# A change to a kernel

A Trainium2 kernel in raw Bass. Each change is traced through the code before it is run; then its result is given, and at the end why.

## The inputs

From the reference program:

~~~python
D_MODEL = 1024
BATCH = 1
SEQ = 256
DEPTH = 2
GRID_W = 64
CTX_LEN = 256
N_MIXERS = 2
N_HEADS = 16
N_KV_HEADS = 4
HEAD_DIM = D_MODEL // N_HEADS
GROUP = N_HEADS // N_KV_HEADS
Q_DIM = N_HEADS * HEAD_DIM
KV_DIM = N_KV_HEADS * HEAD_DIM
WINDOW = 128
BLOCK = 128
ROPE_THETA = 10000.0
ROPE_QUARTER = HEAD_DIM // 4
CONV_WIDTH = 3
D_FF = 2816
N_MOD = 9
RMS_EPS = 1e-6
NEG_INF = -1e30
HALF_STEP = 0.5
DEPTH_2 = 1
HEAD_DIM_2 = 64
ROPE_DIM = HEAD_DIM_2 // 4
ROPE_THETA_2 = 500000.0
NORM_EPS = 1e-6
ATTN_SCALE = HEAD_DIM_2 ** -0.5
NSA_HEADS = 8
NSA_GROUPS = 2
NSA_REP = NSA_HEADS // NSA_GROUPS
CMP_LEN = 32
CMP_STRIDE = 16
CMP_HIDDEN = 256
SEL_BLOCK = 64
SEL_TOPN = 8
WINDOW_2 = 512
WIN_QBLOCK = 128
NSA_QCHUNK = 64
MOBA_HEADS = 8
MOBA_BLOCK = 256
MOBA_TOPK = 3
MOBA_QCHUNK = 16
PAD_MULT = 256
D_FF_2 = ((-(-8 * D_MODEL // 3)) + 255) // 256 * 256
PLE_DIM = 256
IN_COLS = sum(IN_SPLITS)
IN_CUTS = tuple(int(c) for c in np.cumsum(IN_SPLITS)[:-1])
def setup_inputs(seed=0):
    out = dict(first_inputs(seed))
    for name, value in second_inputs(seed + 1).items():
        if name != "x":
            out[name + "_2"] = value
    return out
def setup_inputs(seed=0):
    import zlib
    import numpy as np
    out = dict(_drawn_inputs(seed))
    spreads = {}
    factors = {'attn_sink': 8.0,
     'nsa_q_gain_2': 7.18,
     'nsa_kc_gain_2': 8.0,
     'nsa_ks_gain_2': 8.0,
     'nsa_kw_gain_2': 8.0,
     'nsa_pe_k_2': 8.0,
     'nsa_pe_v_2': 3.951,
     'moba_q_gain_2': 7.178,
     'moba_k_gain_2': 8.0,
     'g_ple_2': 3.98}
    for name, (base, spread) in spreads.items():
        noise = np.random.default_rng([zlib.crc32(name.encode()), seed]).standard_normal(out[name].shape)
        drawn = base * np.exp(spread * noise) if base else spread * noise
        out[name] = __import__('jax').numpy.asarray(drawn.astype(out[name].dtype))
    for name, factor in factors.items():
        out[name] = (out[name] * factor).astype(out[name].dtype)
    return out
~~~

## The kernel

This version passes the check below. Parts that the changes do not touch are left out, as marked.

~~~python
from contextlib import ExitStack
import concourse.bass as bass
from concourse import mybir
F32 = mybir.dt.float32
F32R = mybir.dt.float32r
I32 = mybir.dt.int32
ALU = mybir.AluOpType
ACT = mybir.ActivationFunctionType
ENG = mybir.EngineType
P = 128
D = 1024
NC = D // P
S = 256
T2 = 2 * S
D_FF = 2816
FFN_HALVES = (12, 10)
assert sum(FFN_HALVES) * P == D_FF
N_MOD = 9
HD = 64
EPS = 1e-6
CREDIT = 2
UNIT = 2048
NEG = -1e30
TWO_PI_HI = 6.28125
TWO_PI_MID = 0.0019350051879882812
TWO_PI_LO = 3.019916050561733e-07
PI_SAFE = 3.1415925
class Count:
    def __init__(self, nc, name):
        self.sem = nc.alloc_semaphore(name)
        self.n = 0
    def inc(self, ins, by=1):
        ins.then_inc(self.sem, by)
        self.n += by
        return self.n
def wait(eng, count, value=None):
    value = count.n if value is None else value
    if not isinstance(value, int) or value > 0:
        eng.wait_ge(count.sem, value)
def build(nc, t, out, vec_at):
    pe, dve, act, sp, pool = nc.tensor, nc.vector, nc.scalar, nc.sync, nc.gpsimd
    mem = ExitStack()
    def sb(name, shape, dt=F32, stack=None):
        return (stack or mem).enter_context(nc.sbuf_tensor(name, list(shape), dt))
# ... lines 45 to 47 left out
    swap2 = sb("swap2", [P, P])
    ident, ones, head_ones, swap1 = (mats[:, j, :] for j in range(4))
# ... lines 50 to 53 left out
    gate_tmp = sb("gate_tmp", [P, 2, T2])
    prod = sb("prod", [P, 2, T2])
    sq = sb("sq", [P, 2, T2])
# ... lines 57 to 61 left out
    ps_g = mem.enter_context(nc.psum_tensor("ps_g", [P, 4, 512], F32))
    ps_s = mem.enter_context(nc.psum_tensor("ps_s", [P, 4, 512], F32))
    def vec(name, j=0, n=1):
        a = vec_at[name] + j
        return vecs[:, a:a + n]
    loaded = [Count(nc, f"loaded{j}") for j in range(2)]
    split_hi = Count(nc, "split_hi")
    split_lo = Count(nc, "split_lo")
    unit_done = Count(nc, "unit_done")
    evac = Count(nc, "evac")
# ... lines 72 to 74 left out
    consts_in = Count(nc, "consts_in")
    v_ = Count(nc, "vector_steps")
    a_ = Count(nc, "scalar_steps")
    p_ = Count(nc, "tensor_steps")
    g_ = Count(nc, "pool_steps")
    mod_loaded = [Count(nc, f"mod_loaded{j}") for j in range(2)]
    mod_done = Count(nc, "mod_done")
    mod_kept = Count(nc, "mod_kept")
# ... lines 83 to 86 left out
    def V(ins):
        return v_.inc(ins)
    def A(ins):
        return a_.inc(ins)
    def PEs(ins):
        return p_.inc(ins)
# ... lines 93 to 106 left out
    class Phase:
        def __init__(self, w, n_units, elems, pe_unit, empty, finish=None, pool=None, mods=False):
# ... lines 109 to 135 left out
        def split(self, ul, slot):
            u = self.u0 + ul
            half = self.elems // 2
            wait(act, loaded[slot], (u - slot) * 8 + 16)
            wait(act, unit_done, u - 1)
            for n in range(2):
                cols = slice(n * half, (n + 1) * half)
                act.activation(w_hi[slot][:, cols], w_raw[slot][:, cols], ACT.Copy).then_inc(split_hi.sem, 1)
            for n in range(2):
                cols = slice(n * half, (n + 1) * half)
                wait(dve, split_hi, 2 * u + n + 1)
                dve.tensor_tensor(w_lo[slot][:, cols], w_raw[slot][:, cols], w_hi[slot][:, cols].bitcast(F32),
                                  ALU.subtract).then_inc(split_lo.sem, 1)
        def multiply(self):
            g0 = N_FIRST + mod_kept.n
            def body(i, ready=None):
                for j in range(self.slots):
                    u = self.u0 + 2 * i + j
                    wait(pe, split_lo, 2 * u + 2)
                    wait(pe, evac, CREDIT + u - 1)
                    self.pe_unit(2 * i + j, j, ready if j == 0 else None).then_inc(unit_done.sem, 1)
                    if self.mods:
                        mod_sum(g0 + 2 * i + j, 1 - j)
            body(0, self.ready)
# ... lines 160 to 169 stand in the diff
                if self.finish is not None:
# ... lines 171 to 177 stand in the diff
                        slot_work(2 * i + j, j, self, 2 * i + 2 + j)
            split_hi.n = split_lo.n = 2 * (self.u0 + self.n)
# ... lines 180 to 186 stand in the diff
                        for j in range(2):
                            self.pool(2 * i + j, j)
                else:
                    for j in range(self.slots):
                        self.pool(j, j)
                sq_made.n += self.n
                sq_added.n += self.n
            evac.n = CREDIT + self.u0 + self.n
# ... lines 195 to 200 stand in the diff
    N_FIRST = 2 * NC + 1
# ... lines 202 to 207 stand in the diff
    mod_sb = sb("mod_sb", [P, N_MODS, 2])
    cond = sb("cond", [P, NC, 2])
    b_mod = vecs[:, vec_at["b_mod"]:vec_at["b_mod"] + 2 * N_MODS].rearrange("p (m s) -> p m s", s=2)
    def mod_load(g, slot):
        if isinstance(g, int) and g == N_FIRST + 1:
            wait(sp, v_, first_mods)
        wait(sp, mod_step, STEPS * (g - N_FIRST - 1))
        sp.dma_start(mod_raw[slot][:], t["w_mod"][g]).then_inc(mod_loaded[slot].sem, 16)
# ... lines 216 to 230 left out
    def mod_products(g, slot):
        wait(dve, mod_loaded[slot], (g - N_FIRST - 1 - slot) * 8 + 16)
        wait(dve, mod_done, SUMMED + g - N_FIRST - 1)
        accumulate(slot, mod_raw[slot][:], mod_step, STEPS * (g - N_FIRST))
    def mod_sum(g, slot):
        wait(pe, mod_step, STEPS * (g - N_FIRST + 1))
        wait(pe, mod_kept, g - N_FIRST - 1)
        partition_sum(2 + slot, 0, slot).then_inc(mod_done.sem, 1)
    def mod_keep(g, slot):
        wait(dve, mod_done, SUMMED + g - N_FIRST + 1)
        dve.tensor_tensor(mod_sb[:, g, :], ps_s[:, 2 + slot, 0:2], b_mod[:, g, :], ALU.add).then_inc(mod_kept.sem, 1)
# ... lines 242 to 251 left out
        ready = []
# ... lines 253 to 273 left out
    ring = [gate_tmp[:, 0, :], gate_tmp[:, 1, :], prod[:, 0, :], prod[:, 1, :]]
# ... lines 275 to 302 left out
    def norm_in(h_hi, h_lo, streams, scale, shift=None):
        T = S * streams
        r = rstd_from_sums(T)
        wait(dve, out_lo)
        wait(dve, evac)
        wait(dve, v_)
        wait(dve, a_)
        parts = [slice(S * s, S * s + S) for s in range(streams)]
        multiplied, high, low = [], [], []
        def multiply(c):
            if c >= 4:
                wait(dve, v_, low[c - 4])
            if shift is not None:
                ins = dve.tensor_tensor(ring[c % 4][:, 0:T], x[:, c, 0:T], r, ALU.mult)
            else:
                ins = dve.scalar_tensor_tensor(ring[c % 4][:, 0:T], x[:, c, 0:T], scale(c, 0), r, ALU.mult, ALU.mult)
            multiplied.append(V(ins))
        def to_high(c):
            buf = ring[c % 4]
            wait(act, v_, multiplied[c])
            if shift is not None:
                for s, cols in enumerate(parts):
                    A(act.activation(buf[:, cols], buf[:, cols], ACT.Identity, bias=shift(c, s), scale=scale(c, s)))
                wait(act, a_)
            high.append(A(act.activation(h_hi[:, c, 0:T], buf[:, 0:T], ACT.Copy)))
        def to_low(c):
            wait(dve, a_, high[c])
            low.append(V(dve.tensor_tensor(h_lo[:, c, 0:T], ring[c % 4][:, 0:T], h_hi[:, c, 0:T].bitcast(F32),
                                           ALU.subtract)))
        multiply(0)
        for c in range(NC + 1):
            if c + 1 < NC:
                multiply(c + 1)
            if c < NC:
                to_high(c)
            if c > 0:
                to_low(c - 1)
        return lambda k: wait(pe, v_, low[k])
    def norm_out(streams, scale):
        T = S * streams
# ... lines 343 to 352 left out
        def multiply(c):
            buf = ring[c % 4][:, 0:T]
# ... lines 355 to 363 stand in the diff
        for c in range(NC):
            if c + 1 < NC:
# ... lines 366 to 372 left out
    PARTS = ((0, 0), (0, 1), (1, 0))
    def features(acts, kc, mt, T, k0=0):
        def unit(ul, slot, ready=None):
# ... lines 376 to 387 left out
        def unit(ul, slot, ready=None):
# ... lines 389 to 399 left out
        def empty(ul, u, slot):
            wait(act, unit_done, u + 1)
            wait(act, evac, CREDIT + u - 1)
            act.activation(gate_tmp[:, slot, 0:T], ps_g[:, 2 * slot, 0:T], func).then_inc(gate_made.sem, 1)
            wait(dve, gate_made, made + ul + 1)
            wait(dve, out_lo, lo + ul - 1)
            dve.tensor_tensor(prod[:, slot, 0:T], gate_tmp[:, slot, 0:T], ps_g[:, 2 * slot + 1, 0:T],
                              ALU.mult).then_inc(evac.sem, 1)
# ... lines 408 to 415 left out
        def empty(ul, u, slot):
            wait(act, unit_done, u + 1)
            act.activation(dst[:, bass.ds(ul * mt, mt), 0:T], ps_g[:, 2 * slot:2 * slot + mt, 0:T],
                           func).then_inc(evac.sem, 1)
        return empty
    def add_to(dst, T, mt=1):
        def empty(ul, u, slot):
            wait(dve, unit_done, u + 1)
            d = dst[:, bass.ds(ul * mt, mt), 0:T]
            dve.tensor_tensor(d, d, ps_g[:, 2 * slot:2 * slot + mt, 0:T], ALU.add).then_inc(evac.sem, 1)
# ... lines 426 to 454 left out
    def ffn_first(w_gu, acts, hid, streams, mods=False):
        return Phase(t[w_gu], FFN_HALVES[0], UNIT, features(acts, NC, 2, S * streams),
                     *gated_split(hid, S * streams, ACT.Silu), mods=mods)
    def ffn(gu0, w_gu, w_down, acts, hid, streams, following, mods=False, into=None):
        T = S * streams
        n0, n1 = FFN_HALVES
# ... lines 461 to 472 left out
        dn0.ready = hidden(n0)
# ... lines 474 to 476 left out
        dn1 = Phase(t[w_down + "b"], NC, n1 * P, features(hid, n1, 1, T), add_to(dst, T, 1),
                    *sum_squares(dst, T, 1), mods=mods)
# ... lines 479 to 485 stand in the diff
    h = [sb(f"h{j}", [P, NC, T2], F32R, b1) for j in range(2)]
# ... lines 487 to 493 stand in the diff
    with ExitStack() as early:
        by_four = [y[:].rearrange("p a (b n) -> p (a b) n", n=P).rearrange("p (m k) n -> p m k n", m=4)]
        by_four += [sb(f"w_mod{j}", [P, 4, NC, P], F32, early)[:] for j in range(3)]
        first_mods = mod_first(by_four)
    hid = [sb(f"hid{j}", [P, FFN_HALVES[0], T2], F32R, b1) for j in range(2)]
    def mod_at(layer, k):
        a = (layer * N_MOD + k) * NC
        return mod_sb[:, a:a + NC, :]
# ... lines 502 to 504 left out
    def adaln(layer, k, n, weight, streams):
        def before():
# ... lines 507 to 514 stand in the diff
                                       ALU.mult, ALU.mult))
            norm_out(streams, lambda c, s: ab[:, 1, c, s:s + 1])
        return before, after
    first = ffn_first("gu00", h, hid, 2, True)
# ... lines 519 to 524 left out
    before, after = adaln(0, 0, 0, 0.5, 2)
    first.ready = before()
# ... lines 527 to 552 left out
    def conv_layer(c1, following):
        before, after = adaln(0, 3, 2, 1.0, 2)
        c1.ready = before()
# ... lines 556 to 575 left out
        c3 = Phase(t["conv_out"], NC // 2, UNIT, features(hid, NC, 2, T2), keep(y, T2), *sum_squares(y, T2, 2),
                   mods=True)
        c2.run(c3)
        out_hi.n += NC // 2
        out_lo.n += NC // 2
# ... lines 581 to 587 stand in the diff
    after()
    first = conv_layer(first, lambda: ffn_first("gu01", h, hid, 2, True))
    before, after = adaln(0, 6, 4, 0.5, 2)
    first.ready = before()
    first = ffn(first, "gu01", "dn01", h, hid, 2, lambda: ffn_first("gu10", h, hid, 2, True), True)
    after()
    before, after = adaln(1, 0, 0, 0.5, 2)
    first.ready = before()
# ... lines 596 to 599 left out
    def kv_first():
        units = features(h, NC, 2, T2), tokens(h, 4)
        dst = k_raw, v_tok.rearrange("p (a b) n -> p a (b n)", a=2)
        def kv_keep(ul, u, slot):
            wait(act, unit_done, u + 1)
            act.activation(dst[slot], ps_g[:, 2 * slot:2 * slot + 2, :], ACT.Copy).then_inc(evac.sem, 1)
# ... lines 606 to 616 stand in the diff
    sem_e = Count(nc, "item_exp")
    sem_r = Count(nc, "item_normed")
    sem_t = Count(nc, "item_turned")
    sem_c = Count(nc, "item_copied")
    sem_o = Count(nc, "item_out")
# ... lines 622 to 627 stand in the diff
        for i, it in enumerate(items):
            if it["close"]:
                tiles_done[i] = len(order)
# ... lines 631 to 646 stand in the diff
                sem_m.inc(dve.tensor_scalar(stats[:, 1, i:i + 1], stats[:, 0, i:i + 1], -0.125, None, ALU.mult))
            else:
                sem_m.inc(dve.tensor_scalar(stats[:, 1, i:i + 1], stats[:, 0, i:i + 1], -0.125,
                                            it["neg_sink"], ALU.mult, ALU.min))
        def s_exp(i):
# ... lines 652 to 658 stand in the diff
                ins = act.activation(stats[:, 3, i:i + 1], it["sink"], ACT.Exp, bias=stats[:, 1, i:i + 1])
            sem_e.inc(ins)
        def s_norm(i):
            it = items[i]
            n = it["n"]
            wait(dve, sem_e, b_e + i + 1)
            if it["sink"] is not None:
                V(dve.tensor_tensor(stats[:, 2, i:i + 1], stats[:, 2, i:i + 1], stats[:, 3, i:i + 1], ALU.add))
# ... lines 667 to 673 stand in the diff
                sem_r.inc(dve.tensor_scalar(p, p, stats[:, 4, i:i + 1], it["weight"], ALU.mult, ALU.mult))
# ... lines 675 to 687 stand in the diff
            it = items[i]
            n = it["n"]
            w = min(P, n)
            m = -(-n // P) * P
# ... lines 692 to 698 stand in the diff
            w = min(P, n)
            wait(pe, sem_c, b_c + i + 1)
# ... lines 701 to 710 left out
        def s_keep(i):
# ... lines 712 to 717 left out
            wait(dve, a_)
            sem_k.inc(dve.tensor_tensor(o_dst[1][:, tile, 0:S], ps_s[:, n % 2, 0:S],
# ... lines 720 to 722 left out
        for e in (a_, evac):
# ... lines 724 to 732 stand in the diff
    def attn_layer(kv, following):
        before, after = adaln(1, 3, 2, 1.0, 2)
        kv.ready = before()
        yf = y[:].rearrange("p a b -> p (a b)")
        q = yf[:, 0:8 * S].rearrange("p (a n) -> p a n", a=8)
        k = yf[:, 8 * S:12 * S].rearrange("p (a n) -> p a n", a=2)
# ... lines 739 to 744 stand in the diff
        wo = Phase(t["attn_o"], NC // 2, UNIT, features(hid, NC, 2, S), keep(y, S), *sum_squares(y, S, 2))
        qp.run(wo)
        wait(pe, evac)
        wait(dve, evac)
        wait(dve, consts_in)
# ... lines 750 to 780 left out
        first = following()
# ... lines 782 to 784 left out
    first = attn_layer(first, lambda: ffn_first("gu11", h, hid, 1))
    before, after = adaln(1, 6, 4, 0.5, 1)
    first.ready = before()
    first = ffn(first, "gu11", "dn11", h, hid, 1, lambda: Phase(t["w_in_a"], 8, UNIT, None, None))
    after()
    for e in (v_, a_, evac):
        wait(act, e)
# ... lines 792 to 798 stand in the diff
    flat = sb("flat", [P, 2, 16, 2, 15], F32, b2)
    rope2 = sb("rope2", [P, 2, S], F32, b2)
# ... lines 801 to 806 stand in the diff
    branch = small[:, 0:48].rearrange("p (q n) -> p q n", q=2)
    hid_c = small[:, 48:168].rearrange("p (k m n) -> p k m n", k=2, m=2)
# ... lines 809 to 814 stand in the diff
        (mod_raw[1][:].rearrange("p a b -> p (a b)"), t["cw1"][1][:, 1024:2048]),
# ... lines 816 to 834 stand in the diff
    tok2 = tokens(h, 2)
    def tok_keep(col):
        def go(ul, u, slot):
            wait(act, unit_done, u + 1)
            c = col(ul)
            act.activation(v_tok[:, :, c:c + S], ps_g[:, 2 * slot, :].rearrange("p (a n) -> p a n", a=2),
                           ACT.Copy).then_inc(evac.sem, 1)
# ... lines 842 to 844 left out
    ph_a.pe_unit, ph_a.empty, ph_a.ready = feat, qk_keep, norm2("g_mix")
    vs_keep = tok_keep(lambda ul: 0)
    def b_keep(ul, u, slot):
        if slot == 0:
            wait(act, unit_done, u + 1)
            act.activation(qk[:, 16:18, :], ps_g[:, 0:2, 0:S], ACT.Copy).then_inc(evac.sem, 1)
# ... lines 851 to 853 left out
    ph_a.run(ph_b)
# ... lines 855 to 871 stand in the diff
            for src in range(2):
                for k in range(4):
                    for n, (wp, ap) in enumerate(PARTS):
                        mm = pe.matmul(ps_g[:, 2 * slot + m, src * S:(src + 1) * S],
# ... lines 876 to 880 left out
    def merge_keep(ul, u, slot):
# ... lines 882 to 885 left out
        dve.tensor_tensor(pa, gates[:, bass.ds(2 * ul, 2), :], ps_g[:, 2 * slot:2 * slot + 2, 0:S],
                          ALU.mult).then_inc(merge.sem, 1)
        dve.tensor_tensor(pb, gates[:, bass.ds(2 * ul + NC, 2), :], ps_g[:, 2 * slot:2 * slot + 2, S:T2],
                          ALU.mult).then_inc(evac.sem, 1)
        wait(dve, merge, 3 * ul + 2)
        wait(dve, evac, CREDIT + u + 1)
        dve.tensor_tensor(pc, pa, pb, ALU.add).then_inc(merge.sem, 1)
        wait(act, merge, 3 * ul + 3)
        act.activation(h[0][:, bass.ds(2 * ul, 2), :], pc, ACT.Copy).then_inc(out_hi.sem, 1)
        wait(dve, out_hi, hi0 + ul + 1)
        dve.tensor_tensor(h[1][:, bass.ds(2 * ul, 2), :], pc, h[0][:, bass.ds(2 * ul, 2), :].bitcast(F32),
# ... lines 897 to 1008 stand in the diff
        for half in range(2):
            head = half * 4 + tile
            rows = slice(half * HD, (half + 1) * HD)
# ... lines 1012 to 1024 left out
        for half in range(2):
# ... lines 1026 to 1044 left out
    first = ffn_first("gu2", h, hid, 1)
# ... lines 1046 to 1048 left out
    first.ready = norm2("g_ffn")
# ... lines 1050 to 1053 left out
    ph_g.ready = norm2("g_ple")
# ... lines 1055 to 1082 left out
def _units(w, kc, cols):
    import numpy as np
    K, N = w.shape
# ... lines 1086 to 1092 left out
def _paired(a, b):
    import numpy as np
    K = a.shape[0]
    return np.stack([a.reshape(K, -1, P), b.reshape(K, -1, P)], axis=2).reshape(K, -1)
def layout(i):
    import numpy as np
    f32 = np.float32
    t, cols, vec_at = {}, [], {}
# ... lines 1101 to 1111 left out
    two = lambda a: np.tile(a, 2)
# ... lines 1113 to 1122 left out
    add("inv_freq", np.tile(np.concatenate([f2, f2, np.zeros(HD - 16, f32)]), 2))
    add("any_block", (np.arange(P) >= 31).astype(f32))
    t["vecs"] = np.ascontiguousarray(np.concatenate(cols, axis=1))
    eye = np.eye(P, dtype=f32)
    head_ones = np.kron(np.eye(2), np.ones((HD, HD))).astype(f32)
    quarter = HD // 4
    def swap(pairs):
        m = np.zeros((P, P), f32)
        for base in (0, HD):
            for lo, hi in pairs:
                m[base + hi, base + lo] = -1.0
                m[base + lo, base + hi] = 1.0
# ... lines 1135 to 1140 stand in the diff
    ang = np.stack([(tok // 64).astype(f32)[:, None] * inv, (tok % 64).astype(f32)[:, None] * inv], axis=1)
    ang = np.repeat(ang[:, :, None, :], 2, axis=2).reshape(S, HD)
    t["rope1"] = np.ascontiguousarray(np.stack([np.tile(np.cos(ang).T, (2, 1)), np.tile(np.sin(ang).T, (2, 1))], axis=1)).astype(f32)
    band = np.zeros((P, 2, T2), f32)
    for qt in range(2):
# ... lines 1146 to 1151 left out
    n0, n1 = FFN_HALVES
# ... lines 1153 to 1205 left out
~~~

## The check

Each version is built for the chip and then run in the instruction-level simulator with its race detector on. The run must end, and the outputs must be finite and agree with the reference within bounds. A version can fail by a data race, a semaphore race, a deadlock, NaN or inf, wrong values, a read of memory that it has not written, or a refusal by the build. The simulator fills memory that was never written with NaN and refuses most reads of bytes that still belong to an earlier tile. The race detector takes semaphore waits and drains, with what follows from them, as order. Queue order serves between TensorE's matmuls and transposes, except in the row-tile case below; on another engine it does not order a compute instruction's write after an earlier compute instruction's read, whatever the distance. It also counts as data races, when nothing orders them, two engines on one PSUM bank and 32-partition quadrant, reads included; two matmuls from different row tiles of one tiling mode into one bank and quadrant; and two Pool instructions in which different Q7 cores both read or both write the same 16 partitions, the cores being counted from each operand's start partition. A wait on an engine's compute instruction covers its earlier compute instructions. Most reads of SBUF or PSUM bytes last written under another tensor's name are refused, padding included.

## Change 1, to the kernel above

~~~diff
--- before.py
+++ after.py
@@ -160,10 +160,10 @@
             if self.nb > 1:
                 with nc.Fori(1, self.nb, engines=(ENG.PE,)) as i:
                     body(i)
-        def run(self, after=None):
+        def run(self, after=None, put_off=False):
             self.multiply()
             g0 = N_FIRST + mod_kept.n
-            def slot_work(ul, j, following, ul_following):
+            def slot_work(ul, j, following, ul_following, last=False):
                 self.empty(ul, self.u0 + ul, j)
                 if following is not None:
                     following.split(ul_following, j)
@@ -171,7 +171,10 @@
                     self.finish(ul, self.u0 + ul, j)
                 if self.mods:
                     mod_keep(g0 + ul, 1 - j)
-                    mod_products(g0 + ul + 1, j)
+                    if last and put_off:
+                        deferred.append((g0 + ul + 1, j))
+                    else:
+                        mod_products(g0 + ul + 1, j)
             if self.nb > 1:
                 with nc.Fori(0, self.nb - 1, engines=(ENG.DVE, ENG.Activation)) as i:
                     for j in range(2):
@@ -180,7 +183,7 @@
             unit_done.n = self.u0 + self.n
             for j in range(self.slots):
                 ul = 2 * self.nb - 2 + j
-                slot_work(ul, j, after if after is not None and j < after.n else None, j)
+                slot_work(ul, j, after if after is not None and j < after.n else None, j, j == 1)
             if self.pool is not None:
                 if self.nb > 1:
                     with nc.Fori(0, self.nb, engines=(ENG.Pool,)) as i:
@@ -195,6 +198,21 @@
             if self.mods:
                 mod_done.n += self.n
                 mod_kept.n += self.n
+        def run_beside(self, sides, after):
+            for ul in range(self.n):
+                u, j = self.u0 + ul, ul % 2
+                wait(pe, split_lo, 2 * u + 2)
+                wait(pe, evac, CREDIT + u - 1)
+                self.pe_unit(ul, j, None).then_inc(unit_done.sem, 1)
+                self.empty(ul, u, j)
+                if ul + 2 < self.n:
+                    self.split(ul + 2, j)
+                else:
+                    after.split(ul + 2 - self.n, j)
+                sides[ul]()
+            split_hi.n = split_lo.n = 2 * (self.u0 + self.n)
+            unit_done.n = self.u0 + self.n
+            evac.n = CREDIT + self.u0 + self.n
         def first_splits(self):
             for j in range(self.slots):
                 self.split(j, j)
@@ -202,6 +220,7 @@
     N_MODS = 2 * N_MOD * NC
     STEPS = 2 * NC
     SUMMED = NC
+    deferred = []
     mods_sent = [N_FIRST]
     mods_ahead = [N_FIRST]
     mod_raw = [sb(f"mod_raw{j}", [P, NC, P]) for j in range(2)]
@@ -355,9 +374,9 @@
             wait(dve, a_, scaled[c])
             multiplied.append(V(dve.tensor_tensor(buf, buf, r, ALU.mult)))
         def ahead():
+            wait(act, v_)
             to_scaled(0)
             to_scaled(1)
-        wait(act, v_)
         r = rstd_from_sums(T, ahead)
         wait(act, p_)
         multiply(0)
@@ -479,7 +498,7 @@
         gu1.run(dn1)
         dn1.ready = hidden(n1)
         first = following()
-        dn1.run(first)
+        dn1.run(first, put_off=True)
         return first
     ab = sb("ab", [P, 2, NC, 2])
     b1 = ExitStack()
@@ -487,7 +506,7 @@
     wide = sb("wide", [P, NC, 2, S + 2], F32, b1)
     band = mod_raw[0][:].rearrange("p a b -> p (a b)").rearrange("p (q n) -> p q n", q=2)
     rope1 = mod_raw[1][:, 0:4, :].rearrange("p a b -> p (a b)").rearrange("p (q n) -> p q n", q=2)
-    score_slots = [gate_tmp[:, 0, :], gate_tmp[:, 1, :], sq[:, 0, :]]
+    score_slots = [gate_tmp[:, 0, :], gate_tmp[:, 1, :], sq[:, 0, :], sq[:, 1, :]]
     wait(pe, a_, A(act.activation(cond[:], vec("cond", 0, 2 * NC).rearrange("p (k s) -> p k s", s=2), ACT.Silu)))
     wait(dve, a_)
     wait(act, v_)
@@ -507,8 +526,11 @@
             wait(dve, mod_kept)
             V(dve.scalar_tensor_tensor(ab[:, 0], mod_at(layer, k + 1), 1.0, g_at(layer, n), ALU.add, ALU.mult))
             wait(act, v_)
-            return norm_in(h[0], h[1], streams, lambda c, s: ab[:, 0, c, s:s + 1],
-                           lambda c, s: mod_at(layer, k)[:, c, s:s + 1])
+            ready = norm_in(h[0], h[1], streams, lambda c, s: ab[:, 0, c, s:s + 1],
+                            lambda c, s: mod_at(layer, k)[:, c, s:s + 1])
+            while deferred:
+                mod_products(*deferred.pop())
+            return ready
         def after(streams=streams):
             wait(dve, mod_kept)
             V(dve.scalar_tensor_tensor(ab[:, 1], mod_at(layer, k + 2), weight, g_at(layer, n + 1),
@@ -581,7 +603,7 @@
         wait(act, out_lo)
         c3.ready = lambda k: wait(pe, out_lo, base + k // 2 + 1)
         first = following()
-        c3.run(first)
+        c3.run(first, put_off=True)
         after()
         return first
     first = ffn(first, "gu00", "dn00", h, hid, 2, conv_first, True)
@@ -606,11 +628,6 @@
         mod_load(N_MODS - 1, 1)
         return Phase(t["attn_kv"], 2, UNIT, lambda ul, slot, ready: units[slot](ul, slot, ready), kv_keep)
     first = ffn(first, "gu10", "dn10", h, hid, 2, kv_first, True)
-    assert mod_kept.n + N_FIRST == N_MODS - 1
-    mod_sum(N_MODS - 1, 1)
-    mod_keep(N_MODS - 1, 1)
-    mod_done.n += 1
-    mod_kept.n += 1
     after()
     sem_s = Count(nc, "item_scores")
     sem_m = Count(nc, "item_max")
@@ -622,6 +639,7 @@
     sem_k = Count(nc, "tile_kept")
     def attention(items, o_dst, scratch, probs):
         N = len(items)
+        turned = [ps_g[:, 3, :], ps_s[:, 2, :], ps_s[:, 3, :]]
         b_s, b_m, b_e, b_r, b_t, b_c, b_o, b_k = (c.n for c in (sem_s, sem_m, sem_e, sem_r, sem_t, sem_c, sem_o, sem_k))
         tiles_done = {}
         order = []
@@ -631,16 +649,16 @@
                 order.append(it["tile"])
         def s_scores(i):
             it = items[i]
-            if i >= 2:
-                wait(pe, sem_m, b_m + i - 1)
-            sem_s.inc(pe.matmul(ps_g[:, i % 2, 0:it["n"]], it["q"], it["k"], start=True, stop=True))
+            if i >= 3:
+                wait(pe, sem_m, b_m + i - 2)
+            sem_s.inc(pe.matmul(ps_g[:, i % 3, 0:it["n"]], it["q"], it["k"], start=True, stop=True))
         def s_max(i):
             it = items[i]
             n = it["n"]
             wait(dve, sem_s, b_s + i + 1)
-            if i >= 3:
-                wait(dve, sem_t, b_t + i - 2)
-            V(dve.tensor_tensor_reduce(scratch[i % 3][:, 0:n], ps_g[:, i % 2, 0:n], it["mask"], 1.0, -3.0e38,
+            if i >= 4:
+                wait(dve, sem_t, b_t + i - 3)
+            V(dve.tensor_tensor_reduce(scratch[i % 4][:, 0:n], ps_g[:, i % 3, 0:n], it["mask"], 1.0, -3.0e38,
                                        ALU.add, ALU.max, stats[:, 0, i:i + 1]))
             wait(dve, v_)
             if it["sink"] is None:
@@ -652,7 +670,7 @@
             it = items[i]
             n = it["n"]
             wait(act, sem_m, b_m + i + 1)
-            ins = act.activation(scratch[i % 3][:, 0:n], scratch[i % 3][:, 0:n], ACT.Exp,
+            ins = act.activation(scratch[i % 4][:, 0:n], scratch[i % 4][:, 0:n], ACT.Exp,
                                  bias=stats[:, 1, i:i + 1], scale=0.125, accum_out=stats[:, 2, i:i + 1])
             if it["sink"] is not None:
                 A(ins)
@@ -667,7 +685,7 @@
                 wait(dve, v_)
             V(dve.reciprocal(stats[:, 4, i:i + 1], stats[:, 2, i:i + 1]))
             wait(dve, v_)
-            p = scratch[i % 3][:, 0:n]
+            p = scratch[i % 4][:, 0:n]
             if it["weight"] is None:
                 sem_r.inc(dve.tensor_scalar(p, p, stats[:, 4, i:i + 1], None, ALU.mult))
             else:
@@ -675,13 +693,13 @@
         def s_turn(i):
             it = items[i]
             wait(pe, sem_r, b_r + i + 1)
-            if i >= 2:
-                wait(pe, sem_c, b_c + i - 1)
+            if i >= 3:
+                wait(pe, sem_c, b_c + i - 2)
             k = 0
             while k * P < it["n"]:
                 w = min(P, it["n"] - k * P)
-                ins = pe.transpose(ps_g[0:w, 2 + i % 2, k * P:(k + 1) * P],
-                                   scratch[i % 3][:, k * P:k * P + w], ident)
+                ins = pe.transpose(turned[i % 3][0:w, k * P:(k + 1) * P],
+                                   scratch[i % 4][:, k * P:k * P + w], ident)
                 k += 1
             sem_t.inc(ins)
         def s_copy(i):
@@ -692,7 +710,7 @@
             wait(act, sem_t, b_t + i + 1)
             if i >= 2:
                 wait(act, sem_o, b_o + i - 1)
-            sem_c.inc(act.activation(probs[0:w, i % 2, 0:m], ps_g[0:w, 2 + i % 2, 0:m], ACT.Copy))
+            sem_c.inc(act.activation(probs[0:w, i % 2, 0:m], turned[i % 3][0:w, 0:m], ACT.Copy))
         def s_out(i):
             it = items[i]
             n = it["n"]
@@ -724,9 +742,9 @@
             wait(dve, e)
         for e in (v_, p_):
             wait(act, e)
-        for s in range(N + 6):
-            for stage, lag in ((s_scores, 0), (s_max, 0), (s_exp, 0), (s_norm, 1), (s_turn, 2), (s_copy, 2),
-                               (s_out, 3), (s_keep, 4)):
+        for s in range(N + 7):
+            for stage, lag in ((s_scores, 0), (s_max, 0), (s_exp, 0), (s_norm, 1), (s_turn, 3), (s_copy, 3),
+                               (s_out, 4), (s_keep, 5)):
                 if 0 <= s - lag < N:
                     stage(s - lag)
         wait(pe, sem_k)
@@ -739,6 +757,11 @@
         m1 = yf[:, 12 * S:14 * S].rearrange("p (a n) -> p a n", a=2)
         qp = Phase(t["attn_q"], NC // 2, UNIT, features(h, NC, 2, S), keep(q_raw, S))
         kv.run(qp)
+        assert mod_kept.n + N_FIRST == N_MODS - 1
+        mod_sum(N_MODS - 1, 1)
+        mod_keep(N_MODS - 1, 1)
+        mod_done.n += 1
+        mod_kept.n += 1
         wait(act, mod_done)
         for dst, src in ((band, t["band"]), (rope1, t["rope1"])):
             consts_in.inc(act.dma_start(dst, src), 16)
@@ -792,7 +815,6 @@
     b1.close()
     b2 = ExitStack()
     h = [sb(f"b2_h{j}", [P, NC, S], F32R, b2) for j in range(2)]
-    hid = [sb(f"b2_hid{j}", [P, FFN_HALVES[0], S], F32R, b2) for j in range(2)]
     qk = sb("qk", [P, 18, S], F32, b2)
     gates = sb("gates", [P, 2 * NC, S], F32, b2)
     v_tok = sb("v_tok", [P, 2, 3 * S], F32, b2)
@@ -801,6 +823,7 @@
     causal = sb("causal", [P, S + 30], F32, b2)
     gn = [sb(f"gn{j}", [P, NC * 24], F32R, b2) for j in range(2)]
     small = sb("small", [P, 320], F32, b2)
+    small_i = sb("small_i", [P, S], I32, b2)
     gate_n = sb("gate_n", [P, NC * 24], F32, b2)
     pos_i = sb("pos_i", [P, S], I32, b2)
     p_in = sb("p_in", [P, 2, S], F32, b2)
@@ -809,6 +832,13 @@
     kc = small[:, 168:183]
     kc_tmp = small[:, 184:199]
     yt = y[:].rearrange("p a b -> p (a b)").rearrange("p (a n) -> p a n", n=S)
+    NT = 14
+    early = ExitStack()
+    to_row = sb("to_row", [P, NT, 2 * NT], F32, early)
+    from_row = sb("from_row", [2 * NT, NT, P], F32, early)
+    gate_t = sb("gate_t", [24, S], F32, early)
+    hid_t = sb("hid_t", [30, 2, S], F32, early)
+    rows = sb("rows", [2 * NT, S], F32, early)
     loads2 = [
         (x[:, :, S:T2], t["cw1"][0].rearrange("p (k n) -> p k n", k=8)),
         (mod_raw[0][:].rearrange("p a b -> p (a b)"), t["cw1"][1][:, 0:1024]),
@@ -816,19 +846,20 @@
         (y[:, 0:4, :].rearrange("p a b -> p (a b)"), t["cw1"][2]),
         (y[:, 4:8, :].rearrange("p a b -> p (a b)"), t["cw1"][3]),
         (causal[:], t["causal"]),
+        (to_row[:], t["to_row"]),
+        (from_row[:], t["from_row"]),
         (gate_n[:], t["gate_n"]),
         (p_in[:], t["p"]),
         (pos_i[:], t["positions"].partition_broadcast(P)),
     ]
     for dst, src in loads2:
         consts_in.inc(act.dma_start(dst, src), 16)
-    def compress_w(kv, jp, m):
-        cols = slice(m * P, (m + 1) * P)
+    def compress_w(kv, jp):
         if kv == 1:
-            return yt[:, jp, cols]
+            return yt[:, jp, :]
         if jp < 8:
-            return x[:, jp, S + m * P:S + (m + 1) * P]
-        return mod_raw[(jp - 8) // 4][:, 2 * (jp % 4) + m, :]
+            return x[:, jp, S:T2]
+        return mod_raw[(jp - 8) // 4][:, 2 * (jp % 4):2 * (jp % 4) + 2, :].rearrange("p a b -> p (a b)")
     def norm2(name):
         return norm_in(h[0], h[1], 1, lambda c, s: vec(name, c))
     feat = features(h, NC, 2, S)
@@ -855,17 +886,207 @@
     ph_c = Phase(t["w_in_c"], 2, UNIT, tok2, tok_keep(lambda ul: S + ul * S))
     ph_b.run(ph_c)
     ph_d = Phase(t["w_in_d"], 8, UNIT, feat, keep(gates, S, 2, ACT.Sigmoid))
-    ph_c.run(ph_d)
     wait(act, consts_in)
-    wait(dve, a_, A(act.activation(gn[0][:], gate_n[:], ACT.Copy)))
-    wait(pe, v_, V(dve.tensor_tensor(gn[1][:], gate_n[:], gn[0][:].bitcast(F32), ALU.subtract)))
-    for qt in range(2):
+    wait(dve, consts_in)
+    wait(dve, evac)
+    def branch_matmuls():
+        wait(pe, v_)
         for k in range(NC):
             for n, (wp, ap) in enumerate(PARTS):
-                mm = pe.matmul(ps_s[:, 2 + qt, 0:24], h[ap][:, k, qt * P:(qt + 1) * P],
-                               gn[wp][:, k * 24:(k + 1) * 24], start=(k == 0 and n == 0),
-                               stop=(k == NC - 1 and n == 2))
-    PEs(mm)
+                mm = pe.matmul(ps_s[0:24, 2, 0:S], gn[wp][:, k * 24:(k + 1) * 24], h[ap][:, k, :],
+                               start=(k == 0 and n == 0), stop=(k == NC - 1 and n == 2))
+        wait(act, p_, PEs(mm))
+        A(act.activation(gate_t[:], ps_s[0:24, 2, 0:S], ACT.Sigmoid))
+    def branch_gates():
+        wait(pe, a_)
+        for qt in range(2):
+            mm = pe.transpose(ps_s[:, 3, qt * 24:(qt + 1) * 24], gate_t[:, qt * P:(qt + 1) * P], ident[0:24, 0:24])
+        wait(act, p_, PEs(mm))
+        wait(dve, a_, A(act.activation(branch, ps_s[:, 3, 0:48].rearrange("p (q n) -> p q n", q=2), ACT.Copy)))
+        comp = branch.rearrange("p q (h b) -> p q h b", b=3)
+        V(dve.tensor_scalar(comp[:, 0, :, 0], comp[:, 0, :, 0], vec("any_block"), None, ALU.mult))
+    pos_f, turns, kf, ang = (sq[:, 0, 0:S], sq[:, 0, S:T2], sq[:, 1, 0:S], sq[:, 1, S:T2])
+    k_int = small_i[:]
+    def step(ins):
+        V(ins)
+        wait(dve, v_)
+    def angles(n, quarter_turn, shift):
+        rope = rope2[:, n, :]
+        step(dve.tensor_scalar(turns, ang, 0.15915494309189535, quarter_turn, ALU.mult, ALU.add))
+        step(dve.tensor_copy(k_int, turns))
+        step(dve.tensor_copy(kf, k_int))
+        step(dve.scalar_tensor_tensor(rope, kf, -TWO_PI_HI, ang, ALU.mult, ALU.add))
+        step(dve.scalar_tensor_tensor(rope, kf, -TWO_PI_MID, rope, ALU.mult, ALU.add))
+        step(dve.scalar_tensor_tensor(rope, kf, -TWO_PI_LO, rope, ALU.mult, ALU.add))
+        step(dve.tensor_scalar(rope, rope, shift, PI_SAFE, ALU.add, ALU.min))
+        step(dve.tensor_scalar(rope, rope, -PI_SAFE, None, ALU.max))
+    def flatten(kv):
+        pe_col = vec("pe_k" if kv == 0 else "pe_v", 0, 16)
+        for g in range(2):
+            for odd in range(2):
+                half = slice(odd * HD, (odd + 1) * HD)
+                by16 = qk[half, 14 + 2 * kv + g, :].rearrange("p (c j) -> p j c", j=16)
+                for late in range(2):
+                    V(dve.tensor_tensor(flat[half, kv, 8 * late:8 * late + 8, g, :],
+                                        by16[:, odd:16:2, late:late + 15],
+                                        pe_col[half, 8 * late:8 * late + 8].unsqueeze(2).to_broadcast([HD, 8, 15]),
+                                        ALU.add))
+    def compress(kv):
+        wait(pe, a_)
+        wait(pe, v_)
+        for jp in range(16):
+            mm = pe.matmul(ps_s[0:30, 1, 0:S], flat[:, kv, jp, :, :].rearrange("p g c -> p (g c)"), compress_w(kv, jp),
+                           start=(jp == 0), stop=(jp == 15))
+        wait(act, p_, PEs(mm))
+        A(act.activation(hid_t[:, kv, :], ps_s[0:30, 1, 0:S], ACT.Silu))
+    def turn_hidden():
+        wait(pe, a_)
+        for kv in range(2):
+            for m in range(2):
+                mm = pe.transpose(ps_s[:, 1, 30 * (2 * kv + m):30 * (2 * kv + m) + 30], hid_t[:, kv, m * P:(m + 1) * P],
+                                  ident[0:30, 0:30])
+        wait(act, p_, PEs(mm))
+        A(act.activation(hid_c[:].rearrange("p k m n -> p (k m n)"), ps_s[:, 1, 0:120], ACT.Copy))
+    v_cmp = flat[0:15, 1, 0:5, :, :].rearrange("p a b c -> p (a b c)")[:, 0:2 * HD]
+    KC = slice(128, 143)
+    def compress_second():
+        wait(pe, a_)
+        for g in range(2):
+            for m in range(2):
+                mm = pe.matmul(ps_s[g * HD:(g + 1) * HD, 1, KC], vec("cw2_k", m * HD, HD),
+                               hid_c[:, 0, m, g * 15:g * 15 + 15], start=(m == 0), stop=(m == 1))
+        for g in range(2):
+            for m in range(2):
+                mm = pe.matmul(ps_s[0:15, 1, S + g * HD:S + (g + 1) * HD], hid_c[:, 1, m, g * 15:g * 15 + 15],
+                               vec("cw2_v", m * HD, HD), start=(m == 0), stop=(m == 1))
+        PEs(mm)
+    def square(pair):
+        A(act.activation(ring[pair % 4].rearrange("p (a n) -> p a n", a=2), qk[:, 2 * pair:2 * pair + 2, :],
+                         ACT.Square))
+    def sum_rows(pairs):
+        wait(pe, a_)
+        for j in [2 * pair + n for pair in pairs for n in range(2)]:
+            mm = pe.matmul(ps_s[0:2 * NT, 0, 0:S], to_row[:, j, :], ring[j // 2 % 4][:, S * (j % 2):S * (j % 2) + S],
+                           start=(j == 0), stop=(j == NT - 1))
+        PEs(mm)
+    def rstd_rows():
+        wait(dve, p_)
+        wait(act, v_, V(dve.tensor_scalar(rows[:], ps_s[0:2 * NT, 0, 0:S], 1.0 / HD, EPS, ALU.mult, ALU.add)))
+        wait(dve, a_, A(act.activation(rows[:], rows[:], ACT.Sqrt)))
+        V(dve.reciprocal(rows[:], rows[:]))
+    BANKS = (2, 3, 0)
+    def spread(pairs):
+        wait(pe, v_)
+        for n, pair in enumerate(pairs):
+            for j in (2 * pair, 2 * pair + 1):
+                mm = pe.matmul(ps_s[:, BANKS[n], S * (j % 2):S * (j % 2) + S], from_row[:, j, :], rows[:],
+                               start=True, stop=True)
+            PEs(mm)
+    def normalise(pairs):
+        wait(dve, p_)
+        for n, pair in enumerate(pairs):
+            for j in (2 * pair, 2 * pair + 1):
+                V(dve.scalar_tensor_tensor(qk[:, j, :], qk[:, j, :], vec("qk_gain", j),
+                                           ps_s[:, BANKS[n], S * (j % 2):S * (j % 2) + S], ALU.mult, ALU.mult))
+    cos2, sin2 = rope2[:, 0:1, :], rope2[:, 1:2, :]
+    def swap(pairs, n0=0):
+        wait(pe, v_)
+        for n, pair in enumerate(pairs):
+            PEs(pe.matmul(ps_s[:, BANKS[n0 + n], :], swap2[:], qk[:, 2 * pair:2 * pair + 2, :], start=True, stop=True))
+    def rotate(pairs, n0=0):
+        wait(pool, p_)
+        wait(pool, v_)
+        wait(pool, a_)
+        wait(dve, p_)
+        sines = []
+        for n, pair in enumerate(pairs):
+            two = qk[:, 2 * pair:2 * pair + 2, :]
+            g_.inc(pool.tensor_tensor(two, two, cos2.to_broadcast([P, 2, S]), ALU.mult))
+            m1 = ring[pair % 4].rearrange("p (a n) -> p a n", a=2)
+            V(dve.tensor_tensor(m1, ps_s[:, BANKS[n0 + n], :].rearrange("p (a n) -> p a n", a=2),
+                                sin2.to_broadcast([P, 2, S]), ALU.mult))
+            sines.append((two, m1))
+        wait(dve, v_)
+        g0 = g_.n - len(pairs)
+        for n, (two, m1) in enumerate(sines):
+            wait(dve, g_, g0 + n + 1)
+            V(dve.tensor_tensor(two, two, m1, ALU.add))
+    def kc_first():
+        wait(act, p_)
+        A(act.activation(kc, ps_s[:, 1, KC], ACT.Copy))
+        A(act.activation(v_cmp, ps_s[0:15, 1, S:S + 2 * HD], ACT.Copy))
+        wait(act, a_)
+        A(act.activation(kc_tmp, kc, ACT.Square))
+    def kc_sum():
+        wait(pe, a_)
+        PEs(pe.matmul(ps_s[:, 1, KC], head_ones, kc_tmp, start=True, stop=True))
+    def kc_norm():
+        wait(dve, p_)
+        wait(act, v_, V(dve.tensor_scalar(kc_tmp, ps_s[:, 1, KC], 1.0 / HD, EPS, ALU.mult, ALU.add)))
+        wait(dve, a_, A(act.activation(kc_tmp, kc_tmp, ACT.Sqrt)))
+        step(dve.reciprocal(kc_tmp, kc_tmp))
+        V(dve.scalar_tensor_tensor(kc, kc, vec("kc_gain"), kc_tmp, ALU.mult, ALU.mult))
+    def kc_swap():
+        wait(pe, v_)
+        PEs(pe.matmul(ps_s[:, 1, KC], swap2[:], kc, start=True, stop=True))
+    def kc_rotate():
+        ends = slice(31, S, 16)
+        wait(dve, p_)
+        V(dve.tensor_tensor(kc_tmp, ps_s[:, 1, KC], rope2[:, 1, ends], ALU.mult))
+        step(dve.tensor_tensor(kc, kc, rope2[:, 0, ends], ALU.mult))
+        V(dve.tensor_tensor(kc, kc, kc_tmp, ALU.add))
+    def side_c0():
+        wait(dve, a_, A(act.activation(gn[0][:], gate_n[:], ACT.Copy)))
+        V(dve.tensor_tensor(gn[1][:], gate_n[:], gn[0][:].bitcast(F32), ALU.subtract))
+        flatten(0)
+        step(dve.tensor_copy(pos_f, pos_i[:]))
+        step(dve.tensor_scalar(ang, pos_f, vec("inv_freq"), None, ALU.mult))
+    def side_c1():
+        branch_matmuls()
+        angles(0, 0.25, 1.5707963267948966)
+        for pair in range(4):
+            square(pair)
+    def side_d0():
+        sum_rows(range(4))
+        angles(1, 0.0, 0.0)
+        flatten(1)
+        wait(act, p_)
+        for pair in range(4, 7):
+            square(pair)
+    def side_d1():
+        branch_gates()
+        sum_rows(range(4, 7))
+        rstd_rows()
+    def side_d2():
+        compress(0)
+    def side_d3():
+        spread((0, 1, 2))
+        normalise((0, 1, 2))
+        wait(act, v_)
+        A(act.activation(rope2[:], rope2[:], ACT.Sin))
+    def side_d4():
+        spread((3, 4, 5))
+        normalise((3, 4, 5))
+        compress(1)
+    def side_d5():
+        spread((6,))
+        normalise((6,))
+        swap((0, 1), 1)
+        rotate((0, 1), 1)
+        turn_hidden()
+    def side_d6():
+        compress_second()
+        kc_first()
+        swap((2, 3, 4))
+        rotate((2, 3, 4))
+        kc_sum()
+        kc_norm()
+    def side_d7():
+        swap((5, 6))
+        kc_swap()
+        rotate((5, 6))
+        kc_rotate()
+    ph_c.run_beside([side_c0, side_c1], ph_d)
     def up_unit(ul, slot, ready):
         w = [w_[slot][:].rearrange("p (k n) -> p k n", k=NC) for w_ in (w_hi, w_lo)]
         for m in range(2):
@@ -897,112 +1118,12 @@
                           ALU.subtract).then_inc(merge.sem, 1)
     hi0 = out_hi.n
     ph_up = Phase(t["w_up"], 4, UNIT, up_unit, merge_keep)
-    ph_d.run(ph_up)
-    wait(act, p_)
-    wait(dve, a_, A(act.activation(branch, ps_s[:, 2:4, 0:24], ACT.Sigmoid)))
-    comp = branch.rearrange("p q (h b) -> p q h b", b=3)
-    V(dve.tensor_scalar(comp[:, 0, :, 0], comp[:, 0, :, 0], vec("any_block"), None, ALU.mult))
-    wait(dve, consts_in)
-    wait(dve, evac)
-    pos_f, turns, kf, ang = (sq[:, 0, 0:S], sq[:, 0, S:T2], sq[:, 1, 0:S], sq[:, 1, S:T2])
-    k_int = prod[:, 1, S:T2].bitcast(I32)
-    def step(ins):
-        V(ins)
-        wait(dve, v_)
-    step(dve.tensor_copy(pos_f, pos_i[:]))
-    step(dve.tensor_scalar(ang, pos_f, vec("inv_freq"), None, ALU.mult))
-    for n, (quarter_turn, shift) in enumerate(((0.25, 1.5707963267948966), (0.0, 0.0))):
-        r = rope2[:, n, :]
-        step(dve.tensor_scalar(turns, ang, 0.15915494309189535, quarter_turn, ALU.mult, ALU.add))
-        step(dve.tensor_copy(k_int, turns))
-        step(dve.tensor_copy(kf, k_int))
-        step(dve.scalar_tensor_tensor(r, kf, -TWO_PI_HI, ang, ALU.mult, ALU.add))
-        step(dve.scalar_tensor_tensor(r, kf, -TWO_PI_MID, r, ALU.mult, ALU.add))
-        step(dve.scalar_tensor_tensor(r, kf, -TWO_PI_LO, r, ALU.mult, ALU.add))
-        step(dve.tensor_scalar(r, r, shift, PI_SAFE, ALU.add, ALU.min))
-        step(dve.tensor_scalar(r, r, -PI_SAFE, None, ALU.max))
-    wait(act, v_)
-    A(act.activation(rope2[:], rope2[:], ACT.Sin))
-    for kv in range(2):
-        pe_col = vec("pe_k" if kv == 0 else "pe_v", 0, 16)
-        for g in range(2):
-            for odd in range(2):
-                rows = slice(odd * HD, (odd + 1) * HD)
-                by16 = qk[rows, 14 + 2 * kv + g, :].rearrange("p (c j) -> p j c", j=16)
-                for late in range(2):
-                    V(dve.tensor_tensor(flat[rows, kv, 8 * late:8 * late + 8, g, :],
-                                        by16[:, odd:16:2, late:late + 15],
-                                        pe_col[rows, 8 * late:8 * late + 8].unsqueeze(2).to_broadcast([HD, 8, 15]),
-                                        ALU.add))
-    wait(pe, v_)
-    wait(pe, consts_in)
-    for kv in range(2):
-        for m in range(2):
-            for jp in range(16):
-                mm = pe.matmul(ps_s[:, kv, m * 32:m * 32 + 30], compress_w(kv, jp, m),
-                               flat[:, kv, jp, :, :].rearrange("p g c -> p (g c)"),
-                               start=(jp == 0), stop=(jp == 15))
-        PEs(mm)
-        wait(act, p_)
-        A(act.activation(hid_c[:, kv, :, :], ps_s[:, kv, 0:64].rearrange("p (m n) -> p m n", m=2)[:, :, 0:30], ACT.Silu))
-    wait(pe, a_)
-    for g in range(2):
-        for m in range(2):
-            mm = pe.matmul(ps_s[g * HD:(g + 1) * HD, 2, 0:15], vec("cw2_k", m * HD, HD),
-                           hid_c[:, 0, m, g * 15:g * 15 + 15], start=(m == 0), stop=(m == 1))
-    PEs(mm)
-    for g in range(2):
-        for m in range(2):
-            mm = pe.matmul(ps_s[0:15, 3, g * HD:(g + 1) * HD], hid_c[:, 1, m, g * 15:g * 15 + 15],
-                           vec("cw2_v", m * HD, HD), start=(m == 0), stop=(m == 1))
-    PEs(mm)
-    v_cmp = flat[0:15, 1, 0:5, :, :].rearrange("p a b c -> p (a b c)")[:, 0:2 * HD]
-    wait(act, p_)
-    wait(dve, a_, A(act.activation(kc, ps_s[:, 2, 0:15], ACT.Copy)))
-    A(act.activation(v_cmp, ps_s[0:15, 3, 0:2 * HD], ACT.Copy))
-    NT = 14
-    for e in (p_, v_, a_, evac):
-        wait(act, e)
-    A(act.activation(yt[:, 0:NT, :], qk[:, 0:NT, :], ACT.Square))
-    A(act.activation(kc_tmp, kc, ACT.Square))
-    wait(pe, a_)
-    banks = [ps_g[:, j, :] for j in range(4)] + [ps_s[:, j, :] for j in range(4)]
-    for j in range(NT // 2):
-        PEs(pe.matmul(banks[j], head_ones, yt[:, 2 * j:2 * j + 2, :], start=True, stop=True))
-    PEs(pe.matmul(banks[7][:, 0:15], head_ones, kc_tmp, start=True, stop=True))
-    wait(dve, p_)
-    for j in range(NT // 2):
-        V(dve.tensor_scalar(yt[:, 2 * j:2 * j + 2, :].rearrange("p a n -> p (a n)"), banks[j], 1.0 / HD, EPS,
-                            ALU.mult, ALU.add))
-    V(dve.tensor_scalar(kc_tmp, banks[7][:, 0:15], 1.0 / HD, EPS, ALU.mult, ALU.add))
-    wait(act, v_)
-    A(act.activation(yt[:, 0:NT, :], yt[:, 0:NT, :], ACT.Sqrt))
-    A(act.activation(kc_tmp, kc_tmp, ACT.Sqrt))
-    wait(dve, a_)
-    V(dve.reciprocal(yt[:, 0:NT, :], yt[:, 0:NT, :]))
-    V(dve.reciprocal(kc_tmp, kc_tmp))
-    wait(dve, v_)
-    for j in range(NT):
-        V(dve.scalar_tensor_tensor(qk[:, j, :], qk[:, j, :], vec("qk_gain", j), yt[:, j, :], ALU.mult, ALU.mult))
-    V(dve.scalar_tensor_tensor(kc, kc, vec("kc_gain"), kc_tmp, ALU.mult, ALU.mult))
-    wait(pe, v_)
-    for j in range(NT // 2):
-        PEs(pe.matmul(banks[j], swap2[:], qk[:, 2 * j:2 * j + 2, :], start=True, stop=True))
-    PEs(pe.matmul(banks[7][:, 0:15], swap2[:], kc, start=True, stop=True))
-    wait(dve, p_)
-    wait(dve, v_)
-    cos2, sin2 = rope2[:, 0:1, :], rope2[:, 1:2, :]
-    for j in range(NT // 2):
-        V(dve.tensor_tensor(yt[:, 2 * j:2 * j + 2, :], banks[j].rearrange("p (a n) -> p a n", a=2),
-                            sin2.to_broadcast([P, 2, S]), ALU.mult))
-    V(dve.tensor_tensor(qk[:, 0:NT, :], qk[:, 0:NT, :], cos2.to_broadcast([P, NT, S]), ALU.mult))
-    ends = slice(31, S, 16)
-    V(dve.tensor_tensor(kc_tmp, banks[7][:, 0:15], rope2[:, 1, ends], ALU.mult))
-    V(dve.tensor_tensor(kc, kc, rope2[:, 0, ends], ALU.mult))
-    wait(dve, v_)
-    V(dve.tensor_tensor(qk[:, 0:NT, :], qk[:, 0:NT, :], yt[:, 0:NT, :], ALU.add))
-    V(dve.tensor_tensor(kc, kc, kc_tmp, ALU.add))
-    wait(dve, v_)
+    wait(pool, evac)
+    ph_d.run_beside([side_d0, side_d1, side_d2, side_d3, side_d4, side_d5, side_d6, side_d7], ph_up)
+    for e in (pe, dve, act):
+        wait(e, v_)
+    early.close()
+    hid = [sb(f"b2_hid{j}", [P, FFN_HALVES[0], S], F32R, b2) for j in range(2)]
     items = []
     no_sink = dict(sink=None, neg_sink=None)
     for tile in range(4):
@@ -1135,6 +1256,9 @@
         return m
     swap1 = swap([(b + j, b + quarter + j) for b in (0, 2 * quarter) for j in range(quarter)])
     t["mats"] = np.ascontiguousarray(np.stack([eye, np.ones((P, P), f32), head_ones, swap1], axis=1))
+    to_row = np.kron(np.eye(14), np.repeat(np.eye(2), HD, axis=0)).astype(f32)
+    t["to_row"] = np.ascontiguousarray(to_row.reshape(14, P, 28).transpose(1, 0, 2))
+    t["from_row"] = np.ascontiguousarray(to_row.reshape(14, P, 28).transpose(2, 0, 1))
     t["swap2"] = swap([(j, 8 + j) for j in range(8)])
     tok = np.arange(S)
     inv = (np.float32(10000.0) ** (-np.arange(quarter, dtype=f32) / np.float32(quarter))).astype(f32)
~~~

### Trace

1. Hunks in order.
 - `run` gains `put_off`, and `slot_work` gains `last`, which parks the final `mod_products` in `deferred`.
 - New `run_beside`: unrolled units, with one side function per unit.
 - `norm_out`: `wait(act, v_)` moves into `ahead`.
 - `dn1` and `c3` run with `put_off=True`; `before` pops `deferred` after `norm_in`.
 - `score_slots` gains `sq[:, 1]`.
 - The last `mod_sum`/`mod_keep` moves after `kv.run(qp)`.
 - Attention: scores on ps_g 0-2, `turned` on ps_g 3 and ps_s 2, 3, scratch modulo 4, turn lag 3.
 - Section two: `hid` allocated late; new `small_i`, `to_row`, `from_row`, `gate_t`, `hid_t`, `rows`; wide `compress_w`; all preparation becomes sides in ps_s.
 - `layout` adds `to_row` and `from_row`.

2. Deferred products. The last slot of a phase parks `(g0 + ul + 1, 1)`. The next phase first runs `mod_sum(g0, 1)` on PE, waiting for mod_step STEPS*(g0-N_FIRST+1). Can PE stall for ever? DVE emits the product after `norm_in`, whose PE sums are emitted before the phase's `multiply`, and the product's own mod_done wait concerns an earlier sum. `following.split(1, 1)` comes before the parked call, as it did before, so the weight load's own wait does not depend on it. A later `mod_load` only waits longer. Each parked call is popped by the next `before()`: conv, gu01, gu10 and attention each call one. No cycle.

3. Final modulation. `mod_sum(N_MODS - 1, 1)` writes ps_s bank 3 and `mod_keep` reads it on DVE. Does a later PE write to bank 3 follow that read? `qp` has 4 units; its units 2 and 3 wait for split_lo from DVE splits emitted after `mod_keep`, and a wait on an engine's compute instruction covers its earlier compute instructions. The act DMAs into `mod_raw` wait `mod_done`, which follows the products. Column 143 is needed only by the last `after`. Closed.

4. `norm_out`. `to_scaled` is the printed act work that reads `ab`; its wait now directly precedes it. The body of `rstd_from_sums` is left out, but `norm2` has no act wait of its own in front of the call, so it likely does not lean on one there.

5. Attention counts.
 - `s_scores(3)` waits b_m+1, which is max 0 on bank 0.
 - `s_max(4)` waits b_t+1, turn 0; at s=4 turn 0 was emitted at s=3.
 - `s_turn(3)` waits b_c+1, copy 0.
 - `s_copy(2)` waits b_o+1, out 0, emitted at s=4, while copy 2 comes at s=5.
 - The last keep is at s=N+4, inside N+7.
 - ps_g 2 is now written by scores 2 with no wait of its own. In the second use PE waits `v_` after DVE splits that followed act's last evacuation; in the first, `wait(pe, evac)` stands printed.
 - ps_s 2 and 3 follow sem_r, hence DVE's entry waits. `s_out` keeps ps_s 0 and 1.

6. `run_beside`. For ph_c, ul=0 calls `after.split(0, 0)` and ul=1 calls `after.split(1, 1)`. For ph_d, ul=0..5 split 2..7, then ph_up gets 0 and 1. Unit u's evac wait CREDIT+u-1 means unit u-2 emptied, emitted two trips earlier. Every wait looks back in emission order. Counts are set at the end as `run` sets them.

7. First sides. DVE waits consts_in and evac before c0.
 - `branch_matmuls`: stationary [128,24], moving [128,256], out [24,256] in bank 2.
 - `square` on act reads qk that act wrote. Is there an order beyond the queue? Act waits p_, PE waited v_, DVE waited evac. Ordered. The same chain covers the old `ring` readers.
 - `k_int` left `prod` for `small_i`, so the ring squares do not touch it.
 - `sum_rows` opens a bank 0 group at j=0 in d0 and closes at j=13 in d1. Between them PE writes only ps_g and bank 3, so no start clears bank 0's bits, the hazard the Trainium skill's PSUM page describes.
 - Pairs 4-6 reuse ring 0-2 after `wait(act, p_)`.

8. Shapes. `to_row` is (128,14,28) and `from_row` (28,14,128), matching the tiles. `spread` contracts 28 partitions into [128,256] halves. For jp=8..15 `compress_w` gives rows 2*(jp%4) and the next, 256 columns; out is [30,256]. `turn_hidden` turns 30x128 blocks into columns 0..119 of bank 1. KC is 128..142, values 256..383. All stay inside 512. The new PE consumers of DMA data wait `v_`, behind DVE's consts_in.

9. Banks of the later sides. d3 spreads to 2, 3, 0: bank 0 was read by `rstd_rows` (v_), bank 3 by act's branch copy, which DVE waited. d4 waits v_ after normalise. d5 puts pair 6 in bank 2 and swaps in 3 and 0. d6 swaps in 2, 3, 0 after v_ that includes rotate 0 and 1. `kc_sum` overwrites KC after act's reads through a_.

10. `rotate` on DVE reads `sin2`, which act's Sin wrote in d3, with no `wait(dve, a_)`. Is it ordered? `compress(1)` in d4 has `wait(pe, a_)` emitted after Sin, and DVE waits p_ for later swaps. Ordered. Pair 4 rewrites ring 0, read by DVE's add for pair 0; PE's swap waited v_ past that add and DVE waits that swap. Pool multiplies only SBUF operands after p_, v_ and a_; DVE adds after g_ count g0+n+1. All Pool operands start at partition 0, so cores keep their partitions.

11. kc. Square, sum, norm, swap and rotate alternate with p_, v_ or a_ at each hand-off. `ends` 31..255 step 16 gives 15 elements. `v_cmp` overwrites flat kv=1 after p_ covers `compress(1)`.

12. Space and names. Early tiles take 1568+7168+1024+2048+1024 = 12832 bytes; `hid` takes 24576 afterwards, so the later peak grows only by `small_i`, 1024 bytes. The total cannot be formed. `hid` is written before read under its new name, after PE, DVE and act wait v_. The later rebinding of `rows` as a slice comes after the closures ran.

13. No fault is found. The riskiest new access is DVE's read of `sin2` in `rotate`, closed by `wait(pe, a_)` in `compress(1)` followed by `wait(dve, p_)`. The remaining doubt lies in omitted lines. The forecast is a pass.

Verdict before the run: it passes the check (chance of passing: 77 in 100).

### Result

The version passed the check.

## Why change 1 passed

A near version failed with a data race:

~~~text
PsumBankConflict: PSUM bank conflict (core 0): PE WRITE(ps_s) and the earlier Activation READ(ps_s) both use PSUM bank 5, partitions 0-31, and nothing orders them: the earlier instruction is Activation instruction #1119 and engine PE is only synchronized with Activation instructions through #1118.
Prior Instruction I-15851 : ACT Activation wait:S[tensor_steps]>=39 out=[dt.float32@small_set+48:[[320, 128], [1, 60]]] in=[dt.float32@ps_s_set+512:[[2048, 128], [32, 2], [1, 30]], 0, 1, 0] func=ActivationFunctionType.Silu  update:S[scalar_steps]++1
[cut]
~~~

From that version to this one (the hunks that bear on the fault; 3 others are left out):

~~~diff
--- before.py
+++ after.py
@@ -929,9 +932,20 @@
                                         pe_col[half, 8 * late:8 * late + 8].unsqueeze(2).to_broadcast([HD, 8, 15]),
                                         ALU.add))
-    def compress(kv, m):
+    def compress(kv):
+        wait(pe, a_)
+        wait(pe, v_)
         for jp in range(16):
-            mm = pe.matmul(ps_s[:, 1, kv * 64 + m * 32:kv * 64 + m * 32 + 30], compress_w(kv, jp, m),
-                           flat[:, kv, jp, :, :].rearrange("p g c -> p (g c)"), start=(jp == 0), stop=(jp == 15))
-        return PEs(mm)
+            mm = pe.matmul(ps_s[0:30, 1, 0:S], flat[:, kv, jp, :, :].rearrange("p g c -> p (g c)"), compress_w(kv, jp),
+                           start=(jp == 0), stop=(jp == 15))
+        wait(act, p_, PEs(mm))
+        A(act.activation(hid_t[:, kv, :], ps_s[0:30, 1, 0:S], ACT.Silu))
+    def turn_hidden():
+        wait(pe, a_)
+        for kv in range(2):
+            for m in range(2):
+                mm = pe.transpose(ps_s[:, 1, 30 * (2 * kv + m):30 * (2 * kv + m) + 30], hid_t[:, kv, m * P:(m + 1) * P],
+                                  ident[0:30, 0:30])
+        wait(act, p_, PEs(mm))
+        A(act.activation(hid_c[:].rearrange("p k m n -> p (k m n)"), ps_s[:, 1, 0:120], ACT.Copy))
     v_cmp = flat[0:15, 1, 0:5, :, :].rearrange("p a b c -> p (a b c)")[:, 0:2 * HD]
     KC = slice(128, 143)
@@ -1022,8 +1036,4 @@
         step(dve.tensor_tensor(kc, kc, rope2[:, 0, ends], ALU.mult))
         V(dve.tensor_tensor(kc, kc, kc_tmp, ALU.add))
-    def silu_hidden(kv):
-        wait(act, p_)
-        A(act.activation(hid_c[:, kv, :, :],
-                         ps_s[:, 1, kv * 64:kv * 64 + 64].rearrange("p (m n) -> p m n", m=2)[:, :, 0:30], ACT.Silu))
     def side_c0():
         wait(dve, a_, A(act.activation(gn[0][:], gate_n[:], ACT.Copy)))
@@ -1044,39 +1054,36 @@
         for pair in range(4, 7):
             square(pair)
+    def side_d1():
         branch_gates()
-    def side_d1():
         sum_rows(range(4, 7))
         rstd_rows()
-        compress(0, 0)
     def side_d2():
-        compress(0, 1)
+        compress(0)
+    def side_d3():
         spread((0, 1, 2))
         normalise((0, 1, 2))
-        silu_hidden(0)
-    def side_d3():
-        spread((3, 4, 5))
-        normalise((3, 4, 5))
-        compress(1, 0)
         wait(act, v_)
         A(act.activation(rope2[:], rope2[:], ACT.Sin))
     def side_d4():
+        spread((3, 4, 5))
+        normalise((3, 4, 5))
+        compress(1)
+    def side_d5():
         spread((6,))
         normalise((6,))
-        compress(1, 1)
-        silu_hidden(1)
-    def side_d5():
-        swap((0, 1, 2))
-        rotate((0, 1, 2))
+        swap((0, 1), 1)
+        rotate((0, 1), 1)
+        turn_hidden()
+    def side_d6():
         compress_second()
         kc_first()
-    def side_d6():
-        swap((3, 4, 5))
-        rotate((3, 4, 5))
+        swap((2, 3, 4))
+        rotate((2, 3, 4))
         kc_sum()
         kc_norm()
     def side_d7():
-        swap((6,))
+        swap((5, 6))
         kc_swap()
-        rotate((6,))
+        rotate((5, 6))
         kc_rotate()
     ph_c.run_beside([side_c0, side_c1], ph_d)
~~~

The fragile place is bank 1 of `ps_s`, bank 5 in the message. PE compresses kv 0 there, Activation's Silu reads it, then PE compresses kv 1 into the same bank.

In the near version `compress(kv, m)` had no wait. The named read starts at `ps_s_set+512` and writes `small_set+48`, the start of `hid_c`, so it is `silu_hidden(0)`, last in `side_d2`. The message cuts off the PE write; likely it is the first matmul of `compress(1, 0)` in `side_d3`. `spread((3, 4, 5))` before it waits only `v_`, whose last counted steps are those of `normalise((0, 1, 2))`, and these do not follow that Silu; PE does not wait for the later DVE steps. Hence PE knew Activation through #1118, while the Silu is #1119. Its columns 0-29 and 32-61 are disjoint from 64-93, which does not help: the rule, in the message and the PSUM page, goes by bank and quadrant.

Now `compress(kv)` opens with `wait(pe, a_)`, and its Silu is emitted through `A(...)` inside the same function. So `compress(1)` waits for the Silu of `compress(0)`, `turn_hidden` for that of `compress(1)`, and `compress_second` for the copy out of bank 1.

By the PSUM page, a TensorE write at the same time as a ScalarE read in one bank and quadrant raises `PSUM_COLLISION` on trn2; for this kernel that is not run.

The trace in hindsight. The recounts hold: 12832 bytes of early tiles, 24576 for `hid`, 15 elements in `ends`, columns 0..119, and `s_max(4)` waiting b_t+1.

The bank audit in step 9 decided the pass, but it covers banks 0, 2 and 3 and, in bank 1, only `kc_sum`. It skips the hand-off from the Silu of `compress(0)` to `compress(1)`, where the near version raced. Step 10 quotes the protecting `wait(pe, a_)`, but only to order the Sin before `sin2`. That order is real; it is not the one the near run tests.

Step 4 on `rstd_from_sums` and the unformed space total in step 12 rested on left-out lines; the pass settles both for the build and simulator.

To carry over. When PE work is interleaved with Activation evacuations of one PSUM bank, check each next PE write into that bank for a wait that covers the last Activation read, even at disjoint columns; a wait on DVE steps covers it only if one of those steps followed the read.
